# A change to a kernel

A Trainium2 kernel in Tile for eight cores. Each change is traced through the code before it is run; then its result is given, and at the end why.

## The inputs

From the reference program:

~~~python
D_MODEL = 1024
BATCH = 1
SEQ = 256
DEPTH = 2
HEAD_DIM = 64
ATTN_HEADS = 8
ATTN_WIDTH = ATTN_HEADS * HEAD_DIM
GLA_HEADS = 4
GLA_DK = 64
GLA_DV = 128
GLA_K_WIDTH = GLA_HEADS * GLA_DK
GLA_V_WIDTH = GLA_HEADS * GLA_DV
GLA_GATE_RANK = 16
GLA_TAU = 16.0
GLA_CHUNK = 64
MIX_WIDTH = ATTN_WIDTH + GLA_V_WIDTH
IN_WIDTH = 3 * ATTN_WIDTH + 2 * GLA_K_WIDTH + 2 * GLA_V_WIDTH + GLA_GATE_RANK
D_FF = -(-8 * D_MODEL // (3 * 256)) * 256
ROPE_THETA = 500000.0
ROPE_DIM = HEAD_DIM // 4
DILATED_PATTERNS = ((128, 1), (512, 4), (2048, 16))
N_PATTERNS = len(DILATED_PATTERNS)
N_KEYS = DILATED_PATTERNS[0][0] // DILATED_PATTERNS[0][1] + 1
Q_BLOCK = 128
RMS_EPS = 1e-6
kernel_name = "hymba_dilated_gla_hybrid"
F32 = jnp.float32
_drawn_inputs = setup_float32
def setup_float32(seed: int = 0) -> dict:
    key = jax.random.key(0)
    ks = jax.random.split(key, 16)
    L, D = DEPTH, D_MODEL
    def nrm(k, shape, fan_in):
        return jax.random.normal(k, shape, F32) * (fan_in ** -0.5)
    def gain(k, shape):
        return 1.0 + 0.05 * jax.random.normal(k, shape, F32)
    return {
        "x": jax.random.normal(ks[0], (BATCH, SEQ, D), F32),
        "mix_pre_norm": gain(ks[1], (L, D)),
        "mix_post_norm": gain(ks[2], (L, D)),
        "ffn_pre_norm": gain(ks[3], (L, D)),
        "ffn_post_norm": gain(ks[4], (L, D)),
        "w_in": nrm(ks[5], (L, D, IN_WIDTH), D),
        "gla_w_gate_up": nrm(ks[6], (L, GLA_GATE_RANK, GLA_K_WIDTH), GLA_GATE_RANK),
        "gla_b_gate": 0.1 * jax.random.normal(ks[7], (L, GLA_K_WIDTH), F32),
        "gla_out_norm": gain(ks[8], (L, GLA_V_WIDTH)),
        "attn_out_norm": gain(ks[9], (L, ATTN_WIDTH)),
        "w_out": nrm(ks[10], (L, MIX_WIDTH, D), MIX_WIDTH),
        "w_gate": nrm(ks[11], (L, D, D_FF), D),
        "w_up": nrm(ks[12], (L, D, D_FF), D),
        "w_down": nrm(ks[13], (L, D_FF, D), D_FF),
    }
def setup_float32(seed=0):
    import zlib
    import numpy as np
    out = dict(_drawn_inputs(seed))
    spreads = {}
    factors = {}
    for name, (base, spread) in spreads.items():
        noise = np.random.default_rng([zlib.crc32(name.encode()), seed]).standard_normal(out[name].shape)
        drawn = base * np.exp(spread * noise) if base else spread * noise
        out[name] = __import__('jax').numpy.asarray(drawn.astype(out[name].dtype))
    for name, factor in factors.items():
        out[name] = (out[name] * factor).astype(out[name].dtype)
    return out
def setup_inputs():
    return {k: jnp.asarray(v).astype(jnp.bfloat16) for k, v in setup_float32(0).items()}
~~~

## The kernel

This version passes the check below.

~~~python
import numpy as np
import ml_dtypes
import concourse.bass as bass
from concourse import mybir
A = mybir.ActivationFunctionType
O = mybir.AluOpType
BF = mybir.dt.bfloat16
F32 = mybir.dt.float32
CORES = ("core_a", "core_b", "hbm")
PAIRS = ("core_a", "core_b")
EPS = 1e-6
GROUPS = [list(range(8))]
def input_shard_spec():
    return {
        "x": (None, CORES, None),
        "gla_w_gate_up": (None, None, PAIRS),
        "gla_b_gate": (None, PAIRS),
        "w_gate": (None, None, CORES),
        "w_up": (None, None, CORES),
        "w_down": (None, CORES, None),
    }
def _decay_patterns():
    u = np.arange(128)[:, None]
    t = np.arange(128)[None, :]
    def level(half):
        mid = (t // (2 * half)) * 2 * half + half - 1
        return np.where(t > mid, (u > mid) & (u <= t), (u > t) & (u <= mid)) / 16.0
    ref = (t // 8) * 8 + 3
    base = (((u > ref) & (u <= t)).astype(float) - ((u > t) & (u <= ref))) / 16.0
    early, late = (u > t) / 16.0, (u <= t) / 16.0
    return np.concatenate(
        [base, early, level(8), -base, late, level(16), level(64), level(32), level(16)], axis=1
    )
def _block_masks():
    s = np.arange(128)[:, None]
    t = np.arange(128)[None, :]
    eight = (s // 16 == t // 16) & (s % 16 < 8) & (t % 16 >= 8)
    base = (s // 8 == t // 8) & (s <= t)
    return np.concatenate([eight, base], axis=1).astype(float)
def _rope():
    inv = 500000.0 ** (-(np.arange(8) * 2.0) / 16.0)
    ang = np.arange(256)[None, :] * inv[:, None]
    cos, sin = np.ones((64, 256)), np.zeros((64, 256))
    cos[0:8] = cos[8:16] = np.cos(ang)
    sin[0:8], sin[8:16] = np.sin(ang), -np.sin(ang)
    return np.concatenate([np.concatenate([cos / 8, cos]), np.concatenate([sin / 8, sin])], axis=1)
def _attn_mask():
    q = np.arange(256)[:, None]
    k = np.arange(256)[None, :]
    d = q - k
    mult = ((d >= 0) & (d <= 128)).astype(int) + ((d >= 0) & (d % 4 == 0)) + ((d >= 0) & (d % 16 == 0))
    m = np.where(mult > 0, np.log(np.maximum(mult, 1)), -30000.0)
    m = np.concatenate([m[0:128, 0:128], m[128:256, :]], axis=1)
    high = m.astype(ml_dtypes.bfloat16).astype(np.float64)
    return np.concatenate([high, m - high], axis=1)
def _square_consts():
    swap = np.zeros((128, 128))
    for base in (0, 64):
        for i in range(8):
            swap[base + i + 8, base + i] = 1
            swap[base + i, base + i + 8] = 1
    ones_h = np.zeros((128, 128))
    ones_h[0:64, 0:64] = 1.0 / 128
    ones_h[64:128, 64:128] = 1.0 / 512
    return np.concatenate([swap, ones_h], axis=1)
def kernel(tc, ins, outs):
    nc = tc.nc
    E = mybir.EngineType
    with tc.sbuf_pool(name="const", bufs=1) as cp, tc.sbuf_pool(name="wts", bufs=1) as wp, \
            tc.sbuf_pool(name="work", bufs=2) as sp, tc.psum_pool(name="psum", bufs=7) as pp, \
            tc.psum_pool(name="pmain", bufs=1) as pm, \
            tc.manual_schedule(engines={E.PE, E.Activation, E.DVE}):
        _body(tc, ins, outs[0], cp, wp, sp, pp, pm)
def _body(tc, ins, out, cp, wp, sp, pp, pm):
    nc = tc.nc
    V, S, T, G = nc.vector, nc.scalar, nc.tensor, nc.gpsimd
    sync = mybir.DependencyInfo(mybir.DependencyClass.Sync, mybir.DependencyReason.DATA)
    LNEXP, SILU = "natural_log_exp_and_others", "silu_and_others"
    act = S.activation
    bf = lambda a: np.ascontiguousarray(a).astype(ml_dtypes.bfloat16)
    d_sq = nc.inline_tensor(bf(_square_consts()), name="c_sq")
    d_dec = nc.inline_tensor(bf(_decay_patterns()), name="c_dec")
    d_msk = nc.inline_tensor(bf(_block_masks()), name="c_msk")
    d_rope = nc.inline_tensor(bf(_rope()), name="c_rope")
    d_att = nc.inline_tensor(bf(_attn_mask()), name="c_att")
    def ps(cols=512, name="ps", dt=F32):
        return pp.tile([128, cols], dt, name=name, tag="ps")
    x_rows = cp.tile([32, 1024], BF, name="x_rows")
    nc.sync.dma_start(out=x_rows[:], in_=ins["x"][0, :, :])
    pid = nc.sync.partition_id()
    grow = [cp.tile([16, 128], BF, name="grow0"), cp.tile([64, 128], BF, name="grow1")]
    norm_rows = lambda n: ins[n].rearrange("l (k p) -> (l k) p", p=128)
    S.dma_start(out=grow[0][:], in_=norm_rows("mix_pre_norm"))
    S.preload_act_table_set(LNEXP)
    sq_c = cp.tile([128, 256], BF, name="sq_c")
    S.dma_start(out=sq_c[:], in_=d_sq[:])
    rope = cp.tile([128, 2, 256], BF, name="rope")
    att = cp.tile([128, 2, 384], BF, name="att")
    S.dma_start(out=rope[:], in_=d_rope[:].rearrange("p (a t) -> p a t", a=2))
    swap, ones_h = (sq_c[:, 128 * i:128 * i + 128] for i in range(2))
    ident = cp.tile([128, 128], BF, name="ident")
    G.memset(ident[:], 1.0)
    G.affine_select(ident[:], ident[:], [[1, 128]], O.is_equal, 0.0, base=0, channel_multiplier=-1)
    ident = ident[:]
    dec = cp.tile([128, 1152], BF, name="dec")
    msk = cp.tile([128, 2, 128], BF, name="msk")
    w_in, w_g, w_u, w_d, w_o, w_gu = [], [], [], [], [], []
    def dma(after, **kw):
        i = nc.sync.dma_start(**kw)
        if after is not None:
            tc.add_manual_dep(i.ins, after.ins.name, sync, reason="paced load")
    def load_w_in(l, after):
        w = wp.tile([128, 8, 8, 64], BF, name=f"w_in{l}")
        src = ins["w_in"][l].rearrange("(k p) c -> p k c", p=128)
        gu = cp.tile([81, 64], BF, name=f"w_gu{l}")
        own = pid * 64
        pair = (pid // 2) * 64
        dma(after, out=w[:, :, 5, 0:16], in_=src[:, :, 3072:3088])
        dma(after, out=w[:, :, 4, :], in_=src[:, :, bass.ds(own + 2560, 64)])
        w_in.append(w[:].rearrange("p k a c -> p k (a c)"))
        w_gu.append(gu)
        cols = {0: own, 1: own + 512, 6: pair + 1536, 7: pair + 1792, 2: own + 1024, 3: own + 2048}
        def rest(after, which):
            for c in which:
                dma(after, out=w[:, :, c, :], in_=src[:, :, bass.ds(cols[c], 64)])
                if c == 0:
                    dma(after, out=gu[64:80, :], in_=ins["gla_w_gate_up"][l])
                    dma(after, out=gu[80:81, :], in_=ins["gla_b_gate"][l:l + 1, :])
        return rest
    def load_w_out(l, after, pieces):
        if 0 in pieces:
            w_o.append(wp.tile([128, 8, 1024], BF, name=f"w_out{l}"))
        for i in pieces:
            d = slice(512 * (i // 2), 512 * (i // 2) + 512)
            half, base = ((0, 512), (1, 0))[i % 2]
            dma(after, out=w_o[l][64 * half:64 * half + 64, :, d],
                in_=ins["w_out"][l, base:base + 512, d].rearrange("(r p) d -> p r d", p=64))
    def load_ffn_in(l, after, to, name):
        t = wp.tile([128, 8, 352], BF, name=f"{name}{l}")
        dma(after, out=t[:], in_=ins[name][l].rearrange("(k p) c -> p k c", p=128))
        to.append(t)
    def load_ffn_down(l, after):
        wd = wp.tile([128, 3, 1024], BF, name=f"w_d{l}")
        dma(after, out=wd[:, 0:2, :], in_=ins["w_down"][l, 0:256, :].rearrange("(f p) d -> p f d", p=128))
        dma(after, out=wd[0:96, 2, :], in_=ins["w_down"][l, 256:352, :])
        w_d.append(wd)
    rest_w_in = load_w_in(0, None)
    def load_constants(after):
        rest_w_in(after, (0, 1))
        rest_w_in(after, (6, 7))
        dma(after, out=dec[:], in_=d_dec[:])
        dma(after, out=att[:], in_=d_att[:].rearrange("p (a t) -> p a t", a=2))
        rest_w_in(after, (2, 3))
        dma(after, out=msk[:], in_=d_msk[:].rearrange("p (a t) -> p a t", a=2))
    warm = cp.tile([128, 640], BF, name="warm")
    V.memset(warm[:], 0.0)
    ones_d = cp.tile([128, 128], BF, name="ones_d")
    V.memset(ones_d[:], 1.0 / 1024)
    ones_d = ones_d[:]
    eps = cp.tile([128, 1], F32, name="eps")
    V.memset(eps[:], EPS)
    gscale = cp.tile([128, 1], F32, name="gscale")
    V.memset(gscale[0:64], 0.125)
    V.memset(gscale[64:128], 1.0)
    glow = cp.tile([96, 256], BF, name="glow")
    V.memset(glow[64:96], 1.0)
    psm = pm.tile([128, 3, 128], F32, name="psm")
    V.memset(psm[:], 0.0)
    pay = cp.tile([128, 8, 64], BF, name="pay")
    G.memset(pay[64:128, :, 32:64], 0.0)
    def keep_warm(n, rhs=None):
        if n == 0:
            return
        junk = ps(512, "junk")
        for _ in range(n):
            r = warm[:, 128:640] if rhs is None else rhs
            T.matmul(junk[:, 0:r.free_size()], warm[:, 0:128], r, start=True, stop=True)
    rsx = cp.tile([128, 256], F32, name="rsx")
    G.memset(rsx[64:128], 1.0)
    gains = cp.tile([128, 80], F32, name="gains")
    gg = cp.tile([128, 24], F32, name="gg")
    h = cp.tile([128, 8, 32], F32, name="h")
    keep_warm(3)
    px, px2 = ps(256, "px", BF), ps(256, "px2", BF)
    for p in (px, px2):
        for k in range(8):
            T.transpose(p[:, 32 * k:32 * k + 32], x_rows[:, 128 * k:128 * k + 128], ident[0:32, 0:32])
    pg = ps(128, "pg", BF)
    T.transpose(pg[:, 0:16], grow[0][:], ident[0:16, 0:16])
    first_gains = V.tensor_copy(gains[:, 0:16], pg[:, 0:16])
    def transpose_gains():
        pg = ps(128, "pg", BF)
        T.transpose(pg[:, 0:64], grow[1][:], ident[0:64, 0:64])
        V.tensor_copy(gains[:, 16:80], pg[:, 0:64])
        V.tensor_tensor(gg[:, 0:16], gains[:, 16:32], gains[:, 32:48], O.mult)
        return V.tensor_tensor(gg[:, 16:24], gains[:, 48:56], gains[:, 8:16], O.mult)
    def bc(g, lo=0, n=8):
        return g[:, lo:lo + n].unsqueeze(2).to_broadcast([128, n, 32])
    def gain(kind, l, lo=0, n=8):
        return bc(gains, kind * 16 + l * 8 + lo, n)
    def over(rs, n=8):
        return rs[:].unsqueeze(1).to_broadcast([128, n, 32])
    rs_made = []
    def mean(out_, squares):
        for i, (sq, n) in enumerate(squares):
            for k in range(n):
                T.matmul(out_, ones_d, sq[:, k, :], start=i == 0 and k == 0,
                         stop=i == len(squares) - 1 and k == n - 1)
        return out_
    def rstd(ms):
        lg = sp.tile([128, 32], F32, name="lg")
        act(lg[:], ms, A.Ln, bias=eps[:])
        rs = sp.tile([128, 32], F32, name="rs")
        rs_made.append(act(rs[:], lg[:], A.Exp, scale=-0.5))
        return rs
    def exchange(parts, name, shape, **kw):
        got = [sp.tile(s, p.dtype, name=f"{name}{i}") for i, (p, s) in enumerate(zip(parts, shape))]
        with tc.collective(replica_groups=GROUPS, shared_outs=[g[:] for g in got], sems=len(parts)) as cc:
            incs = []
            for g, p, sem in zip(got, parts, cc.sems):
                incs.append(cc.remote_dma_broadcast_einops(g[:], p[:], remote_sem=sem, **kw))
            for g, sem, inc in zip(got, cc.sems, incs):
                cc.wait_inc(sem, inc, acquire=[g[:]])
        return got
    GATHER = dict(repeat="R p f -> S p R f")
    def gather(parts, rs, early, loads):
        ag = [sp.tile([128, 8, 64], BF, name=f"ag{i}") for i in range(4)]
        rsf = sp.tile([128, 8, 32], F32, name="rsf")
        with tc.collective(replica_groups=GROUPS, shared_outs=[a[:] for a in ag] + [rsf[:]], sems=5) as cc:
            for i in range(4):
                inc = cc.remote_dma_broadcast_einops(ag[i][:], parts[i][:], remote_sem=cc.sems[i], **GATHER)
                cc.wait_inc(cc.sems[i], inc, acquire=[ag[i][:]])
            early(ag)
            loads(rs_made[-1])
            inc = cc.remote_dma_broadcast_einops(rsf[:], rs[:], remote_sem=cc.sems[4], **GATHER)
            cc.wait_inc(cc.sems[4], inc, acquire=[rsf[:]])
        return ag, rsf[:].rearrange("p r t -> p (r t)")
    def chunk(ag, k):
        return ag[k // 2][:, :, 32 * (k % 2):32 * (k % 2) + 32]
    def proj(out_, w, lo, n, ag, ks=range(8)):
        for k in ks:
            m = T.matmul(out_, w[:, k, lo:lo + n], chunk(ag, k), start=k == 0, stop=k == 7)
        return m
    parts = []
    for i in range(4):
        hn = sp.tile([128, 64], BF, name=f"hn{i}")
        V.tensor_tensor(hn[:].rearrange("p (k t) -> p k t", k=2),
                        px[:, 64 * i:64 * i + 64].rearrange("p (k t) -> p k t", k=2), gain(0, 0, 2 * i, 2), O.mult)
        parts.append(hn)
    load_constants(first_gains)
    sq = sp.tile([128, 8, 32], BF, name="sq")
    act(sq[:].rearrange("p k t -> p (k t)"), px2[:], A.Square)
    V.tensor_copy(h[:], px[:].rearrange("p (k t) -> p k t", k=8))
    pn = ps(32, "pn")
    rs2 = rstd(mean(pn[:], [(sq, 8)]))
    hms = [sp.tile([128, 32], F32, name="hms")]
    V.tensor_copy(hms[0][:], pn[:])
    GROUPED = ((0, 4), (4, 2), (6, 2))
    def post_norm(part, kind, l, both, hg, keep):
        pw, mg, own, squares, cross, own_sq = [], [], [], [], [], []
        pn = ps(32, "pn")
        def squared(kind, src, n):
            sq = sp.tile([128, n, 32], BF, name=f"{kind}{len(squares)}")
            act(sq[:], src, A.Square)
            return sq
        def mean_of(i):
            for k in range(GROUPED[i][1]):
                T.matmul(pn[:], ones_d, squares[i][:, k, :], start=i == 0 and k == 0, stop=i == 2 and k == 1)
        for i, (lo, n) in enumerate(GROUPED):
            p = part(i)
            pw.append(p)
            squares.append(squared("sq", p, n))
            g = sp.tile([128, n, 32], BF, name=f"mg{i}")
            V.tensor_tensor(g[:], p, bc(both, lo, n), O.mult)
            mg.append(g)
            g = sp.tile([128, n, 32], BF if l else F32, name=f"own{i}")
            V.tensor_tensor(g[:], p, gain(kind, l, lo, n), O.mult)
            own.append(g)
            c = sp.tile([128, n, 32], BF, name=f"cross{i}")
            G.tensor_tensor(c[:], h[:, lo:lo + n], g[:], O.mult)
            cross.append((c, n))
            if i == 1 and kind == 3:
                own_sq.append((squared("own_sq0", own[0][:], 4), 4))
        for i in range(3):
            mean_of(i)
        rs = rstd(pn[:])
        keep_warm(1)
        parts = [sp.tile([128, 64], BF, name=f"hn{i}") for i in range(4)]
        t = [sp.tile([128, 2, 32], BF, name=f"t{i}") for i in range(4)]
        def scaled(i):
            g = mg[max(i - 1, 0)]
            g = g[:, 2 * i:2 * i + 2] if i < 2 else g[:]
            V.tensor_tensor(t[i][:], g, over(rs, 2), O.mult)
        def added(i):
            V.tensor_tensor(parts[i][:].rearrange("p (k t) -> p k t", k=2), t[i][:], hg[:, 2 * i:2 * i + 2], O.add)
        scaled(0)
        added(0)
        q = sp.tile([128, 32], F32, name="q")
        V.tensor_tensor(q[:], rs[:], rs[:], O.mult)
        for i in range(len(own_sq), 3):
            n = GROUPED[i][1]
            own_sq.append((squared(f"own_sq{i}", own[i][:], n), n))
        pc = ps(64, "pc")
        mean(pc[:, 0:32], cross)
        mean(pc[:, 32:64], own_sq)
        if l:
            turn_own(own, squares)
        else:
            keep_warm(keep)
        ms = sp.tile([128, 32], F32, name="ms")
        new = sp.tile([128, 32], F32, name="hms")
        scaled(1)
        scaled(2)
        added(1)
        V.scalar_tensor_tensor(ms[:], pc[:, 0:32], 2.0, rs[:], O.mult, O.mult)
        V.tensor_tensor(q[:], pc[:, 32:64], q[:], O.mult)
        V.tensor_tensor(ms[:], ms[:], hms[0][:], O.add)
        scaled(3)
        added(2)
        V.tensor_tensor(new[:], ms[:], q[:], O.add)
        added(3)
        V.tensor_scalar(new[:], new[:], 0.0, None, O.max)
        hms[0] = new
        rs2 = rstd(new[:])
        if l:
            turned["rs"] = column_rstd(turned["pn"][:], "mix")
        def finish():
            for g, (lo, n) in zip(own, GROUPED):
                V.tensor_tensor(g[:], g[:], over(rs, n), O.mult)
                V.tensor_tensor(h[:, lo:lo + n], h[:, lo:lo + n], g[:], O.add)
        return parts, rs2, finish
    def turn(out_, src, ks, **kw):
        for i, k in enumerate(ks):
            g = k // 2
            T.matmul(out_[32 * g:32 * g + 32, 128 * (k % 2):128 * (k % 2) + 128], src[:, i, :], ident, **kw)
    def column_mean(out_, sq, lo, n):
        for k in range(n):
            for g in range(4):
                T.matmul(out_[32 * g:32 * g + 32], sq[:, k, :], ones_d[:, 0:1], start=lo + k == 0, stop=lo + k == 7)
    def column_rstd(ms, name):
        lg, rs = (sp.tile([128, 1], F32, name=f"{n}_{name}") for n in ("lg", "rs"))
        act(lg[:], ms, A.Ln, bias=eps[:])
        act(rs[:], lg[:], A.Exp, scale=-0.5)
        return rs
    turned = {}
    def turn_h():
        high, low = (sp.tile([128, 8, 32], BF, name=n) for n in ("h_high", "h_low"))
        act(high[:], h[:], A.Copy)
        V.tensor_tensor(low[:], h[:], high[:], O.subtract)
        p = ps(256, "pht")
        for k in range(8):
            for i, src in enumerate((high, low)):
                turn(p, src[:, k:k + 1], (k,), start=i == 0, stop=i == 1)
        turned["h"] = cp.tile([128, 256], F32, name="ht")
        act(turned["h"][:], p[:], A.Copy)
    def turn_own(own, squares):
        turned["own"], turned["pn"] = ps(256, "pot"), ps(1, "pnc")
        for src, sq, (lo, n) in zip(own, squares, GROUPED):
            turn(turned["own"], src, range(lo, lo + n), start=True, stop=True)
            column_mean(turned["pn"], sq, lo, n)
    def update_turned_h():
        V.scalar_tensor_tensor(turned["h"][:], turned["own"][:], turned["rs"][:], turned["h"][:], O.mult, O.add)
    def output(part):
        pn, pt = ps(1, "pnc"), ps(256, "pmt")
        mg, squares = [], []
        for i, (lo, n) in enumerate(GROUPED):
            p = part(i)
            sq = sp.tile([128, n, 32], BF, name=f"sq{i}")
            act(sq[:], p, A.Square)
            squares.append(sq)
            g = sp.tile([128, n, 32], BF, name=f"mg{i}")
            V.tensor_tensor(g[:], p, bc(gains, 56 + lo, n), O.mult)
            mg.append(g)
            if i == 1:
                column_mean(pn, squares[0], *GROUPED[0])
        for i in (1, 2):
            column_mean(pn, squares[i], *GROUPED[i])
        for g, (lo, n) in zip(mg, GROUPED):
            turn(pt, g, range(lo, lo + n), start=True, stop=True)
        rs = column_rstd(pn[:], "out")
        rows = cp.tile([128, 256], BF, name="rows")
        V.scalar_tensor_tensor(rows[:], pt[:], rs[:], turned["h"][:], O.mult, O.add)
        fin = cp.tile([128, 8, 256], BF, name="fin")
        quarters = [slice(32 * i, 32 * i + 32) for i in range(4)]
        with tc.collective(replica_groups=GROUPS, shared_outs=[fin[p] for p in quarters], sems=4) as cc:
            for p, sem in zip(quarters, cc.sems):
                inc = cc.remote_dma_broadcast_einops(fin[p], rows[p], remote_sem=sem, **GATHER)
                cc.wait_inc(sem, inc, acquire=[fin[p]])
        dst = out[0].rearrange("(r p) (g d) -> g p r d", p=32, g=4)
        for g in range(4):
            (nc.sync, nc.scalar)[g % 2].dma_start(out=dst[g], in_=fin[32 * g:32 * g + 32])
    halves = ((0, slice(0, 128)), (1, slice(128, 384)))
    for l in range(2):
        w = w_in[l]
        psc, pd, pqk = [ps(128, "psc0"), ps(256, "psc1")], ps(256, "pd"), ps(256, "pqk")
        B = {}
        def att_mask():
            for c, cols in halves:
                for i in range(2):
                    T.matmul(psc[c][:], ident, att[:, i, cols], start=i == 0, stop=False, skip_group_check=True)
        def early(ag):
            keep_warm(0 if l else 3)
            if l == 0:
                proj(pd[0:80, :], w, 256, 80, ag)
                keep_warm(1)
                return
            att_mask()
            B["pv"] = ps(256, "pv")
            for ks in ((0, 1), (2, 3)):
                proj(pd[0:80, :], w, 256, 80, ag, ks)
                proj(pqk[:], w, 0, 128, ag, ks)
            proj(pd[0:80, :], w, 256, 80, ag, range(4, 8))
            proj(pqk[:], w, 0, 128, ag, range(4, 8))
        def loads(m):
            if l:
                load_w_out(l, m, range(4))
        ag, rsf = gather(parts, rs2, early, loads)
        G.tensor_copy(rsx[0:64], rsf[0:64])
        rsv = sp.tile([128, 256], F32, name="rsv")
        G.tensor_copy(rsv[0:64], rsf[0:64])
        G.tensor_tensor(rsv[64:128], rsf[64:128], rsf[64:128], O.mult)
        t1, t2 = (sp.tile([128, 256], BF, name=f"t{i}") for i in (1, 2))
        gr, gc, sig = (sp.tile([64, 256], F32, name=n) for n in ("gr", "gc", "sig"))
        ab, zc = (sp.tile([128, 128], F32, name=n) for n in ("ab", "zc"))
        la = sp.tile([128, 2, 64], BF, name="la")
        gqk = sp.tile([128, 2, 256], BF, name="gqk")
        ex = sp.tile([128, 2, 4, 128], BF, name="ex")
        x0, x1 = (sp.tile([128, 2, 3, 128], BF, name=n) for n in ("x0", "x1"))
        qk_t = sp.tile([64, 2, 256], BF, name="qk_t")
        q_t, k_t = qk_t[:, 0], qk_t[:, 1]
        mx, sm, rc = (sp.tile([128, 2], F32, name=n) for n in ("mx", "sm", "rc"))
        prob, p_t = (sp.tile([128, 384], BF, name=n) for n in ("prob", "p_t"))
        vt = sp.tile([128, 256], BF, name="vt")
        vv, dg = (sp.tile([128, 2, 128], BF, name=n) for n in ("vv", "dg"))
        am = sp.tile([128, 3, 128], BF, name="am")
        a8 = sp.tile([128, 2, 2, 128], BF, name="a8")
        def s_glow():
            m = V.tensor_tensor(glow[64:80, :], pd[64:80, :], rsf[64:80], O.mult)
            if l == 0:
                load_w_out(l, m, (0, 1, 2))
                for i, n in enumerate(("mix_post_norm", "ffn_pre_norm", "ffn_post_norm")):
                    dma(m, out=grow[1][16 * i:16 * i + 16, :], in_=norm_rows(n))
                for i, n in enumerate(("gla_out_norm", "attn_out_norm")):
                    dma(m, out=grow[1][48:64, 64 * i:64 * i + 64], in_=ins[n].rearrange("l (r p) -> (l r) p", p=64))
        def s_pz():
            B["pz"] = pz = ps(128, "pz")
            for j in range(2):
                T.matmul(pz[:, 64 * j:64 * j + 64], glow[64:81, 128 * j:128 * j + 128], w_gu[l][64:81, :],
                         start=True, stop=True)
        def s_ab():
            act(ab[:], B["pz"][:], A.Abs)
            act(ab[:], ab[:], A.Exp, scale=-1.0)
            act(ab[:], ab[:], A.Ln, bias=1.0)
        def s_zc():
            V.tensor_scalar(zc[:], B["pz"][:], -160.0, 0.0, O.max, O.min)
        def s_la():
            V.tensor_tensor(la[:].rearrange("p j k -> p (j k)"), zc[:], ab[:], O.subtract)
        def s_gr():
            V.tensor_tensor(gr[:], pd[0:64, :], rsf[0:64], O.mult)
        def s_gc():
            V.tensor_scalar(gc[:], gr[:], -80.0, None, O.max)
        def s_sig(i):
            act(sig[:], (gc, sig, sig)[i][:], (A.Exp, A.Ln, A.Exp)[i], scale=(-1.0, 1.0, -1.0)[i], bias=(0.0, 1.0, 0.0)[i])
        def s_pqk(ks):
            proj(pqk[:], w, 0, 128, ag, ks)
        def s_pgk(ks):
            if 0 in ks:
                B["pgk"] = ps(256, "pgk")
            proj(B["pgk"][:], w, 384, 128, ag, ks)
        def s_pv(ks):
            if 0 in ks and l == 0:
                B["pv"] = ps(256, "pv")
            proj(B["pv"][:], w, 128, 128, ag, ks)
        def s_t(i):
            V.tensor_tensor((t1, t2)[i][:], pqk[:], rope[:, i, :], O.mult)
        def s_rope(c):
            if c == 0:
                B["prq"] = ps(512, "prq")
            p = B["prq"][0:64, 256 * c:256 * c + 256]
            T.matmul(p, ident[:, 64 * c:64 * c + 64], t1[:], start=True, stop=False)
            T.matmul(p, swap[:, 64 * c:64 * c + 64], t2[:], start=False, stop=True)
        def s_gqk():
            act(gqk[:, 0], B["pgk"][:], A.Copy, scale=gscale[:])
            with tc.high_priority():
                G.tensor_copy(gqk[0:64, 1], gqk[64:128, 0])
                G.tensor_copy(gqk[64:128, 1], gqk[0:64, 0])
        def s_pe(j):
            B[f"pe{j}"] = pe = ps(512, f"pe{j}")
            if j == 0:
                T.matmul(pe[0:64, :], la[:, j, :], dec[:, 0:512], start=True, stop=True)
            else:
                for lo, hi, at in ((0, 128, 0), (512, 640, 128), (256, 512, 256)):
                    T.matmul(pe[0:64, at:at + hi - lo], la[:, j, :], dec[:, lo:hi], start=True, stop=True)
            T.matmul(pe[64:128, :], la[:, j, :], dec[:, 640:1152], start=True, stop=True)
        def s_ex(j):
            act(ex[:, j].rearrange("p s t -> p (s t)"), B[f"pe{j}"][:], A.Exp)
        def s_x0(j):
            t = slice(128 * j, 128 * j + 128)
            V.tensor_tensor(x0[:, j], ex[:, j, 0:3], gqk[:, 0, t].unsqueeze(1).to_broadcast([128, 3, 128]), O.mult)
        def s_x1(j):
            t = slice(128 * j, 128 * j + 128)
            (G, V)[j].tensor_tensor(x1[:, j], ex[:, j, 1:4], gqk[:, 1, t].unsqueeze(1).to_broadcast([128, 3, 128]), O.mult)
        def s_qk_t():
            V.tensor_tensor(qk_t[:], B["prq"][0:64, :].rearrange("p (c t) -> p c t", c=2),
                            rsf[0:64].unsqueeze(1).to_broadcast([64, 2, 256]), O.mult)
        def s_score():
            T.matmul(psc[0][:], q_t[:, 0:128], k_t[:, 0:128], start=False, stop=True, skip_group_check=True)
            T.matmul(psc[1][:], q_t[:, 128:256], k_t[:], start=False, stop=True, skip_group_check=True)
        def s_max(c):
            V.reduce_max(mx[:, c:c + 1], psc[c][:], axis=mybir.AxisListType.X, negate=True)
        def s_prob(c):
            act(prob[:, halves[c][1]], psc[c][:], A.Exp, bias=mx[:, c:c + 1], accum_out=sm[:, c:c + 1])
        def s_rc():
            V.reciprocal(rc[:], sm[:])
        def s_dg(i):
            V.tensor_scalar(dg[:, i], ident, rc[:, i:i + 1], None, O.mult)
        def s_gla(j):
            for slot, half in ((0, 64), (1, 32), (2, 16)):
                for a in range(0, 128, 2 * half):
                    T.matmul(psm[a:a + half, j, a + half:a + 2 * half], x0[64:128, j, (slot + 1) % 3, a:a + half],
                             x1[64:128, j, slot, a + half:a + 2 * half], start=True, stop=True)
            if j:
                T.matmul(psm[:, 2, :], x1[0:64, 0, 0], x0[0:64, 1, 1], start=True, stop=True)
            B[f"p8{j}"] = p8 = ps(256, f"p8{j}")
            for s in (1, 2):
                T.matmul(p8[:, 128 * s - 128:128 * s], x1[0:64, j, s], x0[0:64, j, (s + 1) % 3], start=True, stop=True)
        def s_am():
            act(am[:], psm[:], A.Copy)
        def s_a8(j):
            V.tensor_tensor(a8[:, j], B[f"p8{j}"][:].rearrange("p (a t) -> p a t", a=2), msk[:], O.mult)
        def s_vt():
            V.tensor_tensor(vt[:], B["pv"][:], rsv[:], O.mult)
        def s_pvt():
            B["pvt"] = ps(256, "pvt", BF)
            for j in range(2):
                T.transpose(B["pvt"][:, 128 * j:128 * j + 128], vt[:, 128 * j:128 * j + 128], ident)
        def s_vv():
            act(vv[:].rearrange("p j c -> p (j c)"), B["pvt"][:], A.Copy)
        def s_pt():
            B["pt"] = pt = ps(384, "pt")
            T.matmul(pt[:, 0:128], prob[:, 0:128], dg[:, 0], start=True, stop=True)
            T.matmul(pt[:, 128:256], prob[:, 128:256], dg[:, 1], start=True, stop=True)
            T.matmul(pt[:, 256:384], prob[:, 256:384], dg[:, 1], start=True, stop=True)
        def s_p_t():
            act(p_t[:], B["pt"][:], A.Copy)
        if l == 0:
            s_glow(); s_gr(); s_pz(); s_ab(); s_gc(); s_sig(0); keep_warm(1); s_pqk(range(8)); s_zc()
            s_la(); s_t(0); s_sig(1); s_t(1); s_rope(0); s_rope(1); s_qk_t(); s_pe(0); s_ex(0)
            s_pgk(range(0, 2)); s_sig(2); s_pgk(range(2, 4)); s_pgk(range(4, 6)); s_pgk(range(6, 8)); att_mask(); s_gqk(); s_x0(0); s_score()
            s_max(0); s_x1(0); s_pe(1); s_prob(0); s_ex(1); s_max(1); s_prob(1); s_pv(range(0, 2)); s_pv(range(2, 4))
            s_pv(range(4, 6)); s_pv(range(6, 8)); s_x1(1); s_x0(1); s_vt(); s_rc(); s_dg(1); s_gla(0); s_gla(1)
            s_pvt(); s_dg(0); s_am(); s_vv(); s_pt(); s_a8(0); s_a8(1); s_p_t(); keep_warm(1)
        else:
            s_glow(); s_pz(); s_t(0); s_ab(); s_pgk(range(0, 2)); s_gr(); s_pgk(range(2, 4)); s_t(1); s_pgk(range(4, 6))
            s_pgk(range(6, 8)); s_rope(0); s_gqk(); s_zc(); s_rope(1); s_la(); s_pe(0); s_gc(); s_qk_t()
            s_sig(0); s_ex(0); s_pe(1); s_pv(range(0, 2)); s_ex(1); s_sig(1); s_x0(0); s_score(); keep_warm(0)
            s_max(0); s_max(1); s_prob(0); s_prob(1); s_sig(2); s_x1(0); s_pv(range(2, 4)); s_pv(range(4, 6)); s_x1(1)
            s_pv(range(6, 8)); s_x0(1); s_vt(); s_gla(0); s_rc(); s_dg(1); s_dg(0); s_gla(1); s_pvt()
            s_a8(0); s_am(); s_vv(); keep_warm(0); s_pt(); keep_warm(0); s_a8(1); s_p_t()
        G.tensor_tensor(pay[0:64, :, 32:64], gr[:].rearrange("p (r t) -> p r t", r=8),
                        sig[:].rearrange("p (r t) -> p r t", r=8), O.mult)
        for j in range(2):
            po = ps(128, f"po{j}")
            gv = vv[:, j, 64:128]
            T.matmul(po[0:64, :], gv, am[:, j], start=True, stop=False)
            if j == 1:
                T.matmul(po[0:64, :], vv[:, 0, 64:128], am[:, 2], start=False, stop=False)
            for a in range(2):
                T.matmul(po[0:64, :], gv, a8[:, j, a], start=False, stop=a == 1)
            T.matmul(po[64:128, :], vv[:, 0, 0:64], p_t[:, 128 * j:128 * j + 128], start=True, stop=j == 0)
            if j == 1:
                T.matmul(po[64:128, :], vv[:, 1, 0:64], p_t[:, 256:384], start=False, stop=True)
            m = V.tensor_tensor(pay[:, 4 * j:4 * j + 4, 0:32], po[:].rearrange("p (r t) -> p r t", r=4),
                            rsx[:, 128 * j:128 * j + 128].rearrange("p (r t) -> p r t", r=4), O.mult)
        if l == 0:
            load_w_out(l, m, (3,))
            transpose_gains()
        if l == 0:
            keep_warm(4)
        else:
            keep_warm(1)
            turn_h()
        load_ffn_in(l, m, w_g, "w_gate")
        load_ffn_in(l, m, w_u, "w_up")
        got, = exchange([pay], "got", [[128, 8, 64]], rearrange="R p S f -> S p R f")
        o_sq = sp.tile([128, 8, 32], BF, name="o_sq")
        V.tensor_tensor(o_sq[:], got[:, :, 0:32], got[:, :, 0:32], O.mult)
        og = sp.tile([128, 4, 2, 32], BF, name="og")
        V.tensor_tensor(og[0:64].rearrange("p a b t -> p (a b) t"), got[0:64, :, 0:32], got[0:64, :, 32:64], O.mult)
        head_gain = gains[:, 64 + 8 * l:72 + 8 * l].unsqueeze(2).to_broadcast([128, 8, 32])
        V.tensor_tensor(og[64:128].rearrange("p a b t -> p (a b) t"), got[64:128, :, 0:32], head_gain[64:128], O.mult)
        V.tensor_tensor(og[0:64].rearrange("p a b t -> p (a b) t"), og[0:64].rearrange("p a b t -> p (a b) t"),
                        head_gain[0:64], O.mult)
        hg = sp.tile([128, 8, 32], BF, name="hg")
        V.tensor_tensor(hg[:], h[:], gain(2, l), O.mult)
        pn = ps(128, "pnh")
        for b in range(2):
            T.matmul(pn[0:64, :].rearrange("p (a t) -> p a t", a=4), ones_h[:, 0:64],
                     o_sq[:].rearrange("p (a b) t -> p a b t", b=2)[:, :, b, :], start=b == 0, stop=b == 1)
        for r in range(8):
            T.matmul(pn[64:128, :].rearrange("p (a t) -> p a t", a=4), ones_h[:, 64:128],
                     o_sq[:, r, :].unsqueeze(1).to_broadcast([128, 4, 32]), start=r == 0, stop=r == 7)
        rh = sp.tile([128, 4, 32], F32, name="rh")
        act(rh[:].rearrange("p a t -> p (a t)"), pn[:], A.Ln, bias=eps[:])
        act(rh[:], rh[:], A.Exp, scale=-0.5)
        mixed = [sp.tile([128, 2, 2, 32], BF, name=f"mixed{i}") for i in range(2)]
        for i in range(2):
            V.tensor_tensor(mixed[i][:], og[:, 2 * i:2 * i + 2],
                            rh[:, 2 * i:2 * i + 2].unsqueeze(2).to_broadcast([128, 2, 2, 32]), O.mult)
        keep_warm(3)
        def w_out_part(i):
            lo, n = GROUPED[i]
            p = ps(128, f"pw{i}")
            for d in range(n):
                c = 128 * (lo + d)
                for r in range(8):
                    T.matmul(p[:, 32 * d:32 * d + 32], w_o[l][:, r, c:c + 128], mixed[r // 4][:, r % 4 // 2, r % 2, :],
                             start=r == 0, stop=r == 7)
            return p[:, 0:32 * n].rearrange("p (k t) -> p k t", k=n)
        parts, rs2, finish = post_norm(w_out_part, 1, l, gg[:, 8 * l:8 * l + 8], hg, keep=3)
        state = {}
        def early(ag):
            keep_warm(5, parts[1][:])
            state["g"], state["u"] = ps(256, "pgt"), ps(256, "pup")
            proj(state["g"][:], w_g[l], 0, 128, ag, range(4))
        if l == 0:
            finish()
        def loads(m):
            load_ffn_down(l, m)
            if l == 0:
                state["rest"] = load_w_in(1, m)
                state["rest"](m, (0, 1, 6, 7))
        ag, rsf = gather(parts, rs2, early, loads)
        S.preload_act_table_set(SILU)
        hid = sp.tile([128, 3, 256], BF, name="hid")
        for f, n in ((0, 128), (1, 128), (2, 96)):
            if f == 0:
                pgt, pup = state["g"], state["u"]
                proj(pup[0:n, :], w_u[l], 0, n, ag, range(4))
                proj(pgt[0:n, :], w_g[l], 0, n, ag, range(4, 8))
                proj(pup[0:n, :], w_u[l], 0, n, ag, range(4, 8))
            else:
                pgt, pup = ps(256, "pgt"), ps(256, "pup")
                proj(pgt[0:n, :], w_g[l], 128 * f, n, ag)
                proj(pup[0:n, :], w_u[l], 128 * f, n, ag)
            gt = sp.tile([128, 256], F32, name="gt")
            V.tensor_tensor(gt[0:n], pgt[0:n, :], rsf[0:n], O.mult)
            si = sp.tile([128, 256], F32, name="si")
            act(si[0:n], gt[0:n], A.Silu)
            up = sp.tile([128, 256], F32, name="up")
            V.tensor_tensor(up[0:n], pup[0:n, :], rsf[0:n], O.mult)
            V.tensor_tensor(hid[0:n, f, :], up[0:n], si[0:n], O.mult)
            if l and f == 0:
                update_turned_h()
        S.preload_act_table_set(LNEXP)
        if l == 0:
            hg = sp.tile([128, 8, 32], BF, name="hg")
            V.tensor_tensor(hg[:], h[:], gain(0, 1), O.mult)
        parts = [sp.tile([128, 8, 2, 32], BF, name=f"pay2{q}") for q in range(4)]
        pdn = [ps(256, f"pdn{d}") for d in range(4)]
        def down(d, fs):
            for f in fs:
                n = 96 if f == 2 else 128
                T.matmul(pdn[d][:], w_d[l][0:n, f, 128 * d:128 * d + 128], hid[0:n, f, :], start=f == 0, stop=f == 2)
        for d in range(4):
            down(d, (0, 1))
        for d in range(8):
            if d < 4:
                down(d, (2,))
            else:
                pdn.append(ps(256, f"pdn{d}"))
                down(d, (0, 1, 2))
            src = pdn[d][:].rearrange("p (r t) -> p r t", r=8)
            if d % 2:
                act(parts[d // 2][:, :, 1, :], src, A.Copy)
            else:
                V.tensor_copy(parts[d // 2][:, :, 0, :], src)
        parts = [p[:].rearrange("p r k t -> p r (k t)") for p in parts]
        part = exchange(parts, "part", [[128, 8, 64]] * 4, rearrange="R p S f -> S p R f")
        def sum_part(i):
            lo, n = GROUPED[i]
            pf = ps(128, f"pf{i}")
            if i == 2 and l == 0:
                keep_warm(1)
            for q in range(lo // 2, (lo + n) // 2):
                for r in range(8):
                    m = T.matmul(pf[:, 64 * q - 32 * lo:64 * q - 32 * lo + 64], ident, part[q][:, r, :], start=r == 0, stop=r == 7)
            if l == 0 and i == 0:
                state["rest"](m, (2, 3))
            return pf[:, 0:32 * n].rearrange("p (k t) -> p k t", k=n)
        if l == 0:
            parts, rs2, finish = post_norm(sum_part, 3, l, gg[:, 16:24], hg, keep=1)
            finish()
        else:
            output(sum_part)
~~~

## The check

Each version is built for the chip and then run in the instruction-level simulator with its race detector on. The run must end, and the outputs must be finite and agree with the reference within bounds. A version can fail by a data race, a semaphore race, a deadlock, NaN or inf, wrong values, a read of memory that it has not written, or a refusal by the build. The simulator fills memory that was never written with NaN and refuses most reads of bytes that still belong to an earlier tile. Tile gives a tile its slot at its first write; tiles of one tag take their slots in the order in which the code first writes them, while other ready work may be reordered; a deadlock over slots is found when the kernel is built.

## Change 1, to the kernel above

~~~diff
--- before.py
+++ after.py
@@ -545,8 +545,8 @@
             act(p_t[:], B["pt"][:], A.Copy)
         if l == 0:
             s_glow(); s_gr(); s_pz(); s_ab(); s_gc(); s_sig(0); keep_warm(1); s_pqk(range(8)); s_zc()
-            s_la(); s_t(0); s_sig(1); s_t(1); s_rope(0); s_rope(1); s_qk_t(); s_pe(0); s_ex(0)
-            s_pgk(range(0, 2)); s_sig(2); s_pgk(range(2, 4)); s_pgk(range(4, 6)); s_pgk(range(6, 8)); att_mask(); s_gqk(); s_x0(0); s_score()
+            s_la(); s_t(0); s_sig(1); s_t(1); s_pe(0); s_rope(0); s_rope(1); s_qk_t(); s_ex(0)
+            s_pgk(range(0, 2)); s_sig(2); s_pgk(range(2, 4)); s_pgk(range(4, 6)); s_pgk(range(6, 8)); s_gqk(); s_x0(0); s_score(); att_mask()
             s_max(0); s_x1(0); s_pe(1); s_prob(0); s_ex(1); s_max(1); s_prob(1); s_pv(range(0, 2)); s_pv(range(2, 4))
             s_pv(range(4, 6)); s_pv(range(6, 8)); s_x1(1); s_x0(1); s_vt(); s_rc(); s_dg(1); s_gla(0); s_gla(1)
             s_pvt(); s_dg(0); s_am(); s_vv(); s_pt(); s_a8(0); s_a8(1); s_p_t(); keep_warm(1)
~~~

### Trace

1. The diff has one hunk, in the `l == 0` schedule string.
   - `s_pe(0)` moves from after `s_qk_t()` to before `s_rope(0)`. It touches tag "ps" tiles `pe0` and `prq`, plus `la`, `dec`, `t1`, `t2`.
   - `att_mask()` moves from before `s_gqk()` to after `s_score()`. It touches `psc[0]` (128 fp32 columns) and `psc[1]` (256 columns), tag "ps".
   - No shape, semaphore or constant changes. The `l == 1` branch is untouched.

2. Flags in the moved pair. `att_mask` issues, for c = 0, 1 and i = 0, 1: `T.matmul(psc[c][:], ident, att[:, i, cols], start=i == 0, stop=False, skip_group_check=True)`. So i = 0 carries start and i = 1 does not. `s_score` issues `T.matmul(psc[0][:], q_t[:, 0:128], k_t[:, 0:128], start=False, stop=True, skip_group_check=True)` and the same for `psc[1]`.
   Old order per bank: start with mask high, add mask low, add the score. New order: score without start, then mask high with start, then mask low.

3. Does the score survive? The Trainium skill's PSUM page says a first matmul clears the written bits over its zone and overwrites its data, while a later one without the flag accumulates where the bit is set. The mask's i = 0 matmul covers all 128 partitions and the same 128 (or 256) columns as the score. Every score element is therefore overwritten by the high part of the mask, and i = 1 adds the low part. After `att_mask`, `psc[c]` holds the mask alone, log multiplicity or -30000, with no q·k term.

4. Could the engine place the mask first anyway? The kernel runs under `tc.manual_schedule(engines={E.PE, E.Activation, E.DVE})`, so the PE order is the written one. The skill's tensor page says matmuls start and complete in program order. Also both write one tile, so a write-after-write dependency holds the order. The mask lands last.

5. Who reads `psc`? `s_max(0)` follows `att_mask` in the string: `V.reduce_max(mx[:, c:c + 1], psc[c][:], ... negate=True)`, then `s_prob(c)` applies Exp with that bias. Both come after the mask write, so they read mask-only data. For row 0 of c = 0, only key 0 is allowed, so probability is 1 and correct; for row 127, keys are weighted 1, 2 or 3 by multiplicity, independent of q and k. The values are finite: the maximum is log 3 or less and masked entries give exp of about -30000, zero. `sm` is at least 1, so `reciprocal` is finite.

6. Does the score's own write fail earlier? It is the first write of `psc0` and `psc1`, without start. It accumulates onto or overwrites whatever the slot's bits say. If a bit is set, the accumulate would read bytes of a previous "ps" tile, or never-written NaN. Is that refused? The task states the simulator refuses most reads of bytes that still belong to an earlier tile. The slots of a 7-deep pool have by then been used by matmul tiles such as `junk`, `px`, `pn` and `pd`, whose bits were set by earlier matmuls: a full-width `junk` from `keep_warm` sets all 512 columns of its bank. So the non-start score matmul into a recycled bank with set bits is an accumulate onto an earlier tile's bytes. Stale bits persist; nothing clears them when a tile is released.

7. Which slots are recycled? By `s_score` the "ps" allocations include junk, px, px2, pg, pn, the early junks, pd, pqk, pz, prq, pe0 and pgk: more than 7, so every bank has been used. `psc0` and `psc1` now take their first write here. The transposes (px, px2, pg) in BF set no bits, but later fp32 matmul tiles reuse those banks. Accumulating on set bits then needs the earlier tile's contents, and this occurs before `att_mask` and before any reader.

8. Slot pressure from moving `s_pe(0)`: live tiles pd, pqk, pe0, prq, and later pgk, then psc0, psc1, total at most 7. Tile order pe0 before prq matches written order. `pe0` needs `la`, made by `s_la()` earlier, and `dec`, loaded by `load_constants`. `s_ex(0)` still follows. No cycle closes; this half holds.

9. Forecast: the `s_pe(0)` move holds. The `att_mask` move erases the scores, certain on every schedule, giving finite wrong attention in layer 0. Ahead of it stands the score matmul accumulating on a bank that belonged to an earlier tile, a read of another tile's data when its bits are set. That access is met first, so the read refusal ranks above the wrong values.

Verdict before the run: it reads memory that it has not written, or goes out of bounds (chance of passing: 2 in 100).

### Result

The version read memory that it had not written, or went out of bounds.

~~~text
concourse.bass_interp.WorkerFailure: Worker process crashed during simulation: 1 (exit code 1), 2 (exit code 1), 4 (exit code 1), 5 (exit code 1), 6 (exit code 1), 7 (exit code 1), 8 (exit code 1)
Worker 1 raised RuntimeError: Attempt to read data for psum tensor psc0_215 (id: 7) accessed memory that's potentially conflicting with
- pd_217 (line 87, id: 9)
(The other workers' errors are in this exception's `raised`, and on stderr.)
~~~

## Trying a fix

Step 6 found this fault: `s_score()` became the first write of `psc0_215` (id 7), with `start=False`, and its accumulate reads bytes that belonged to `pd_217` (id 9). The repair puts `att_mask()`, whose first matmul has start, before the score.

~~~diff
--- before.py
+++ after.py
@@ -547,5 +547,5 @@
             s_glow(); s_gr(); s_pz(); s_ab(); s_gc(); s_sig(0); keep_warm(1); s_pqk(range(8)); s_zc()
             s_la(); s_t(0); s_sig(1); s_t(1); s_pe(0); s_rope(0); s_rope(1); s_qk_t(); s_ex(0)
-            s_pgk(range(0, 2)); s_sig(2); s_pgk(range(2, 4)); s_pgk(range(4, 6)); s_pgk(range(6, 8)); s_gqk(); s_x0(0); s_score(); att_mask()
+            s_pgk(range(0, 2)); s_sig(2); s_pgk(range(2, 4)); s_pgk(range(4, 6)); s_pgk(range(6, 8)); s_gqk(); s_x0(0); att_mask(); s_score()
             s_max(0); s_x1(0); s_pe(1); s_prob(0); s_ex(1); s_max(1); s_prob(1); s_pv(range(0, 2)); s_pv(range(2, 4))
             s_pv(range(4, 6)); s_pv(range(6, 8)); s_x1(1); s_x0(1); s_vt(); s_rc(); s_dg(1); s_gla(0); s_gla(1)
~~~

The mask's `start=True` matmul overwrites each recycled bank before anything accumulates there, and the score is again added to the mask, which also cures the erased scores. `att_mask()` still follows `s_gqk()` and `s_x0(0)`; neither issues a matmul, so TensorE keeps its earlier order at this point. The remaining risk is the early `s_pe(0)`, which takes its slot before `prq`; its inputs `la` and `dec` depend on nothing later, so a slot cycle is unlikely. Chance of passing: 95 in 100.

The patched version passed the check.

The run confirms that both moved calls pass with the mask ahead of the score; the patched version was not run on a chip. The patch cures the fault. The start matmul does not overwrite a whole bank, as the try has it: it clears the bank's written bits and overwrites only the tile's 128 or 256 columns, which are all that the score adds to. The patch gives up issuing the mask after the score, which the flags as written forbid. `s_gqk()` and `s_x0(0)` issue no matmul, so TensorE's order around the mask is the original one. Of the change, the early `s_pe(0)` remains.

## Why change 1 failed

The simulator follows the written-bits and refuses most reads of an earlier tile's bytes. By the Trainium skill's PSUM page a matmul without the start flag adds where the bit is set. Before the change, the `start=i == 0` matmul in `att_mask()` made the first write of `psc[0]` and `psc[1]`, so the score added to the mask only.

On a chip. The late start matmul would overwrite the whole score, stale sum included, so layer 0 attention would ignore q·k (not run).

The trace in hindsight. Step 6 decided it: the first write of `psc0` is an accumulating matmul into a recycled slot.

Step 1 is false in saying that `s_pe(0)` touches `prq`, `t1` and `t2`: those belong to `s_rope`, and `s_pe(0)` touches only `pe0`, `la` and `dec`.

Step 8 is false in listing "live tiles pd, pqk, pe0, prq" beside `psc0`: `pd` is last read in `s_gr()`, before `s_la()`, and the message shows `psc0` overlapping it.

Step 6 is false in listing `px` among tiles whose bits matmuls had set: `px` is a BF transpose output, which sets none, as step 7 says.

The result settles the doubt "when its bits are set". The second fault, scores erased in steps 3 to 5, follows from the flags but was not reached. The patched version lacks it, since its mask precedes the score.

To carry over. When an accumulating PSUM group is reordered, check that the matmul carrying the start flag is still the group's first matmul: otherwise an earlier accumulate adds to a recycled slot's old contents wherever the written bits are set, and the late start erases what was accumulated in the columns it writes.
